# A change to a kernel

A Trainium2 kernel in raw Bass. Each change is traced through the code before it is run; then its result is given, and at the end why.

## The inputs

From the reference program:

~~~python
D_MODEL = 1024
BATCH = 1
SEQ = 512
DEPTH = 1
D_MIX = D_MODEL
D_CONV = D_MIX // 2
CONV_GROUPS = 8
CONV_GROUP_DIM = D_CONV // CONV_GROUPS
CONV_WIDTH = 3
GDN_HEADS = 4
GDN_HEAD_DIM = (D_MIX - D_CONV) // GDN_HEADS
GDN_WIDTH = GDN_HEADS * GDN_HEAD_DIM
GDN_CONV_WIDTH = 4
GDN_CHUNK = 64
D_FF = 2816
NORM_EPS = 1e-6
D_IN_PROJ = 3 * D_CONV + 4 * GDN_WIDTH + 2 * GDN_HEADS
DEPTH_2 = 2
N_A_LAYERS = DEPTH_2 // 2
N_B_LAYERS = DEPTH_2 - N_A_LAYERS
MEM_LEN = 256
MEM_HEADS = 4
MEM_HEAD_DIM = 64
MEM_W = MEM_HEADS * MEM_HEAD_DIM
MIX_W = D_MODEL
MAIN_W = MIX_W - MEM_W
GLA_HEADS = 4
GLA_DV = MAIN_W // GLA_HEADS
GLA_DK = GLA_DV // 2
GLA_RANK = 16
GLA_GATE_NORM = 16.0
GLA_CHUNK = 16
NSA_HEADS = 12
NSA_GROUPS = 4
NSA_HEAD_DIM = MAIN_W // NSA_HEADS
NSA_REP = NSA_HEADS // NSA_GROUPS
CMP_BLOCK = 32
CMP_STRIDE = 16
CMP_HIDDEN = 128
SEL_BLOCK = 64
SEL_TOPK = 16
WINDOW = 512
Q_BLOCK = 64
REL_BUCKETS = 32
REL_MAX_DIST = 128
FFN_DIM = 2816
EPS = 1e-6
def setup_inputs(seed=0):
    out = dict(first_inputs(seed))
    for name, value in second_inputs(seed + 1).items():
        if name != "x":
            out[name + "_2"] = value
    return out
def setup_inputs(seed=0):
    import zlib
    import numpy as np
    out = dict(_drawn_inputs(seed))
    spreads = {}
    factors = {'gdn_A_log': 2.868,
     'gdn_dt_bias': 8.0,
     'gdn_out_norm': 3.243,
     'norm_mix_2': 4.145,
     'norm_mem_2': 8.0,
     'norm_ffn_2': 4.966,
     'conv_b_2': 8.0,
     'gla_b_gate_2': 8.0,
     'gla_out_norm_2': 8.0,
     'kv_norm_2': 8.0,
     'cmp_pos_2': 16.49,
     'cmp_b1_2': 64.0,
     'cmp_b2_2': 200.0,
     'final_norm_2': 22.635,
     'rel_bias_2': 3.527}
    for name, (base, spread) in spreads.items():
        noise = np.random.default_rng([zlib.crc32(name.encode()), seed]).standard_normal(out[name].shape)
        drawn = base * np.exp(spread * noise) if base else spread * noise
        out[name] = jnp.asarray(drawn.astype(out[name].dtype))
    for name, factor in factors.items():
        out[name] = (out[name] * factor).astype(out[name].dtype)
    return out
~~~

## The kernel

This version passes the check below. Parts that the changes do not touch are left out, as marked.

~~~python
import concourse.bass as bass
import numpy as np
from concourse import mybir
from contextlib import ExitStack
ALU = mybir.AluOpType
ACT = mybir.ActivationFunctionType
AX = mybir.AxisListType.X
F32 = mybir.dt.float32
F32R = mybir.dt.float32r
I32 = mybir.dt.int32
P = 128
S = 512
D = 1024
KD = D // P
TT = S // P
# ... lines 16 to 24 left out
class Dense:
    def __init__(self, name, iters, panels, tiles, xs, need, by_rows=False, segments=None):
        self.name, self.iters, self.panels, self.tiles, self.xs, self.need = name, iters, panels, tiles, xs, need
        self.split = len(xs) == 2
        self.segments = segments or []
        if segments:
            return
        if by_rows:
            end = len(panels) - 1
            self.segments = [(len(tiles) - 1, j) for j in range(end)] + [(t, end) for t in range(len(tiles))]
            return
        for t, tile in enumerate(tiles):
            for j in sorted({term[0] for term in tile["terms"]}):
                self.segments.append((t, j))
# ... lines 39 to 41 left out
        self.stages = {s.name: s for s in stages}
        n, splits, segments, landed = 0, 0, 0, [0] * SLOTS
        evac = {"act": 0, "dve": 0}
# ... lines 45 to 52 left out
            s.before = {t["bank"]: bank_last[t["bank"]] for t in s.tiles if t["bank"] in bank_last}
            for t, tile in enumerate(s.tiles):
                bank_last[tile["bank"]] = (tile["by"], self.evac(s, s.iters - 1, t))
# ... lines 56 to 80 left out
    def evac(self, s, i, t):
        e = s.tiles[t]["by"]
        return CREDIT_EV + s.evac0[e] + i * s.evac_step[e] + sum(x["by"] == e for x in s.tiles[:t + 1])
# ... lines 84 to 96 left out
def build(nc, A, out):
    with ExitStack() as ctx:
        sems = {}
        def sem(name):
            if name not in sems:
                sems[name] = ctx.enter_context(nc.semaphore(name))
            return sems[name]
# ... lines 104 to 106 left out
        xH = sb("xH", [P, KD, S], F32R)
        xL = sb("xL", [P, KD, S], F32R)
# ... lines 109 to 111 left out
        xHf = xH[:].bitcast(F32)
        par = sb("par", [P, NPAR])
        ident = sb("ident", [P, P])
        ones = sb("ones", [P, P])
# ... lines 116 to 121 left out
        rstd = sb("rstd", [P, S])
        xn = sq
        gain4 = sb("gain4", [P, KD])
        rcol = sb("rcol", [P, TT])
# ... lines 126 to 142 left out
        bank = [ctx.enter_context(nc.psum_tensor(f"bank{b}", [P, S], F32)) for b in range(8)]
        def panel(w, k, c0, cols, step=0, row0=0, nrow=P, first=0, pitch=None):
            def src(i):
                at = c0 + i * step if step else c0
                return w[row0:row0 + k * nrow, bass.ds(at, cols)].rearrange("(k p) n -> p k n", p=nrow)
            return (nrow, first, (k, cols, pitch), src)
        def features(b, j, cols, at, width=P, k=KD, nk=P, x0=0, by="dve"):
            return {"bank": b, "rows": width, "cols": S, "token": False, "by": by,
                    "terms": [(j, nk, q * cols + at, width, x0 + q) for q in range(k)]}
# ... lines 152 to 156 left out
            tiles = [{"bank": m, "rows": P, "cols": S, "token": False, "by": "dve",
                      "terms": [(f, P, m * P, P, f) for f in range(NF)]} for m in range(KD)]
# ... lines 159 to 179 left out
        def xfill(k):
            return ("x_ready", sum(XFILL[:k + 1]))
# ... lines 182 to 184 left out
        stages = ffn(0, A["ffn1_w_in"][0], A["ffn1_w_out"][0], 0)
# ... lines 186 to 222 left out
        w_kv, w_nsa = A["w_kv_shared_2"], A["nsa_w_in_2"][0]
        def head_pair(t):
            first = t + 3 * (t // 3)
            return [panel(w_nsa, KD, 64 * (first + 3 * half), 64, first=64 * half, pitch=P) for half in range(2)]
        stages += [
            mem_stage(1),
            Dense("kv_f", 1, [[panel(w_kv, KD, c + P * u, P)] for c in (0, 256, 512, 1024) for u in range(2)],
                  [features(t % 4, t, P, 0) for t in range(8)],
                  (xH, xL), xfill(7)),
# ... lines 232 to 243 stand in the diff
        nc_block = ctx.enter_context(nc.Block())
        def xbase(f):
            return sum(XFILL[:f])
        def h_from(name):
            s = plan.stages[name]
            n = len(s.tiles)
            return lambda k: (sem("evac_dve"), plan.evac(s, k // n, k % n))
# ... lines 251 to 265 left out
                            sp.wait_ge(sem("pe_segment"), plan.used(*before))
# ... lines 267 to 291 left out
                act.wait_ge(sem("pe_segment"), plan.used(*before))
# ... lines 293 to 314 left out
        def lo_first(dve, name):
            split_lo(dve, plan.stages[name], 0, 0)
        def lo_ahead(dve, s, i, j):
            if not isinstance(i, int):
                split_lo(dve, *plan.ahead(s, i, j, 1))
            elif s.panel0 + i * len(s.panels) + j + 1 < plan.panels:
# ... lines 321 to 327 stand in the diff
                return
# ... lines 329 to 335 left out
        def dense_pe(pe, name, between=None, after={}):
# ... lines 337 to 343 left out
            else:
                p = plan.order[plan.order.index(s) - 1]
                pe.wait_ge(sem("evac_dve"), plan.evac(p, p.iters - 1, len(p.tiles) - 1))
# ... lines 347 to 350 left out
            def body(i):
                seen = -1
                for t, tile in enumerate(s.tiles):
                    acc = bank[tile["bank"]]
                    earlier = [u for u in range(t) if s.tiles[u]["bank"] == tile["bank"]]
                    later = [u for u in range(t, len(s.tiles)) if s.tiles[u]["bank"] == tile["bank"]]
                    if earlier:
                        pe.wait_ge(sem("evac_" + s.tiles[earlier[-1]]["by"]), plan.evac(s, i, earlier[-1]))
                    elif peeled and isinstance(i, int) and i == 0:
                        if tile["bank"] in s.before:
                            pe.wait_ge(sem("evac_" + s.before[tile["bank"]][0]), s.before[tile["bank"]][1])
                    elif s.iters > 1:
                        pe.wait_ge(sem("evac_" + s.tiles[later[-1]]["by"]), plan.evac(s, i - 1, later[-1]))
# ... lines 364 to 383 left out
                                last.then_inc(sem("pe_segment"), 1)
# ... lines 385 to 400 left out
                            last.then_inc(sem("pe_segment"), 1)
# ... lines 402 to 407 left out
        def dense_act(act, name, evac, between=None, late=0, hook=None, extra={}):
            s = plan.stages[name]
            def body(i):
                fixed = isinstance(i, int)
                for j in range(len(s.panels)):
                    if s.split:
                        split_ahead(act, s, i, j)
                    wait = late if fixed and i == 0 else 0
                    if wait and j + 1 == wait:
                        hook()
                    for t, tile in enumerate(s.tiles):
                        end = max(term[0] for term in tile["terms"])
                        if end == j and j + 1 >= wait or end < j and j + 1 == wait:
                            evac(act, s, i, t)
                    if fixed and (i, j) in extra:
                        extra[i, j]()
            turns(act, s, body, late > 0, between)
        def dense_dve(dve, name, evac, between=None, late=0, hook=None, extra={}):
            s = plan.stages[name]
            def body(i):
                fixed = isinstance(i, int)
                for j in range(len(s.panels)):
                    if s.split:
                        lo_ahead(dve, s, i, j)
                    wait = late if fixed and i == 0 else 0
                    if wait and j + 1 == wait:
                        hook()
                    for t, tile in enumerate(s.tiles):
                        end = max(term[0] for term in tile["terms"])
                        if end == j and j + 1 >= wait or end < j and j + 1 == wait:
                            evac(dve, s, i, t)
                    if fixed and (i, j) in extra:
                        extra[i, j]()
            turns(dve, s, body, late > 0, between)
# ... lines 442 to 449 left out
                act.wait_ge(sem("pe_segment"), plan.used(s, 0, f - 4))
# ... lines 451 to 483 left out
                pe.wait_ge(sem("x_ready"), xbase(5) + f + 1)
# ... lines 485 to 497 left out
                        last.then_inc(sem("pe_segment"), 1)
# ... lines 499 to 515 left out
                        last.then_inc(sem("pe_segment"), 1)
# ... lines 517 to 528 left out
                act.wait_ge(sem("evac_dve"), plan.evac(s, i, t))
                nc.scalar.activation(sg[:, t, :], sg[:, t, :], ACT.Silu).then_inc(sem("silu"), 1)
        def up_evac_dve(dve, s, i, t):
            dve.wait_ge(sem("pe_segment"), plan.full(s, i, t))
# ... lines 533 to 535 left out
                nc.vector.tensor_tensor(sg[:, t, :], bank[t][:], rstd[:], ALU.mult).then_inc(sem("evac_dve"), 1)
                return
            nc.vector.tensor_tensor(g[:, bass.ds(2 * i + t - 2, 1), :], one(bank[t][:]), one(rstd[:]), ALU.mult)\
              .then_inc(sem("evac_dve"), 1)
# ... lines 540 to 542 left out
                    dve.wait_ge(sem("evac_dve"), plan.evac(s, i, u + 2))
# ... lines 544 to 546 left out
            def evac(dve, s, i, t):
                dve.wait_ge(sem("pe_segment"), plan.full(s, i, t))
                h = hT[:, bass.ds(len(s.tiles) * i + t, 1), :]
                b = bank[s.tiles[t]["bank"]][:].rearrange("p (o s) -> p o s", o=1)
                nc.vector.scalar_tensor_tensor(out=h, in0=b, scalar=scale, in1=h, op0=ALU.mult, op1=ALU.add)\
                  .then_inc(sem("evac_dve"), 1)
# ... lines 553 to 566 left out
                                           op0=ALU.mult, op1=ALU.subtract).then_inc(sem("x_ready"), 1)
# ... lines 568 to 602 left out
        def norm_pe(pe, r):
            pe.wait_ge(sem("sq_added"), 7 * r + 7)
            pe.matmul(bank[6 if r == 4 else 7][:], ones[:], rstd2 if r == 4 else rstd[:], start=True, stop=True)\
              .then_inc(sem("sq_summed"), 1)
        def norm_dve(dve, r):
            dve.wait_ge(sem("rms"), 2 * r + 2)
# ... lines 609 to 614 left out
        def rcol_dve(dve, b, n):
            dve.wait_ge(sem("rcol_turned"), n)
            nc.vector.tensor_copy(rcol[:], b[:, 0:TT]).then_inc(sem("rcol"), 1)
        def column(name, k=0):
            c = PAR_AT[name][0] + k
            return par[:, c:c + 1]
# ... lines 621 to 640 left out
        def turn(pe, o, i, k=P):
            return pe.transpose(o, i, ident[0:k, 0:k])
# ... lines 643 to 663 left out
            dve.sem_inc(sem("evac_dve"), CREDIT_EV)
            dve.sem_inc(sem("pe_segment"), CREDIT_PE)
# ... lines 666 to 709 left out
            dve.wait_ge(sem("pe_segment"), plan.full(s, 0, 0))
            nc.vector.tensor_tensor(ab[:, 0, :], bank[0][0:4, :], rstd[0:4], ALU.mult)
            nc.vector.tensor_tensor(ab[:, 1, :], bank[0][32:36, :], rstd[32:36], ALU.mult).then_inc(sem("evac_dve"), 1)
# ... lines 713 to 745 left out
            dve.wait_ge(sem("pe_segment"), plan.full(s, i, t))
            nc.vector.tensor_tensor(U[:, u, :], bank[s.tiles[t]["bank"]][:], rstd[:], ALU.mult)\
              .then_inc(sem("evac_dve"), 1)
        def stage_end(name):
            s = plan.stages[name]
            ends = {}
            for t, tile in enumerate(s.tiles):
                ends[tile["by"]] = plan.evac(s, s.iters - 1, t)
            return [(sem("evac_" + by), v) for by, v in ends.items()]
        def wait_all(eng, pairs):
            for p in pairs:
                eng.wait_ge(*p)
# ... lines 758 to 776 left out
            return (sem("evac_dve"), plan.evac(s, 0, t))
# ... lines 778 to 1058 left out
                      .then_inc(sem("x_ready"), 1)
# ... lines 1060 to 1077 left out
                      .then_inc(sem("x_ready"), 1)
# ... lines 1079 to 1270 left out
                        pe.wait_ge(sem("evac_dve"), plan.evac(s, 0, t - 4))
# ... lines 1272 to 1277 left out
                    pe.wait_ge(sem("x_ready"), xbase(2) + x + 1)
# ... lines 1279 to 1284 left out
                last.then_inc(sem("pe_segment"), 1)
# ... lines 1286 to 1336 left out
        def copy_out(eng, by, dst, src, scale=1.0):
            if by == "act":
                nc.scalar.activation(dst, src, ACT.Copy, scale=scale).then_inc(sem("evac_act"), 1)
            else:
                nc.vector.tensor_copy(dst, src).then_inc(sem("evac_dve"), 1)
        def evac_scaled(place, by):
            def evac(dve, s, i, t):
                if s.tiles[t]["by"] != "dve":
                    return
                dve.wait_ge(sem("pe_segment"), plan.full(s, i, t))
                dst, nrow, ncol, scale = place(i, t)
                src, mult = bank[s.tiles[t]["bank"]][0:nrow, 0:ncol], by[0:nrow]
                if len(dst.shape) == 3:
                    src, mult = one(src), one(mult)
                scaled(dst, src, scale, mult).then_inc(sem("evac_dve"), 1)
            return evac
        def evac_tokens(place, n):
            def evac(act, s, i, t):
                if s.tiles[t]["by"] != "act":
                    return
                if t == 0:
                    act.wait_ge(sem("rcol"), n)
                act.wait_ge(sem("pe_segment"), plan.full(s, i, t))
                dst, nrow, ncol, _ = place(i, t)
                nc.scalar.activation(dst, bank[s.tiles[t]["bank"]][0:nrow, 0:ncol], ACT.Copy,
                                     scale=rcol[:, t % TT:t % TT + 1]).then_inc(sem("evac_act"), 1)
            return evac
        def evac_to(by, place):
            def evac(eng, s, i, t):
                if s.tiles[t]["by"] != by:
                    return
                eng.wait_ge(sem("pe_segment"), plan.full(s, i, t))
                dst, nrow, ncol, scale = place(i, t)
                src = bank[s.tiles[t]["bank"]][0:nrow, 0:ncol]
                if len(dst.shape) == 3:
                    src = src.rearrange("p (o s) -> p o s", o=1)
                copy_out(eng, by, dst, src, scale)
# ... lines 1374 to 1380 left out
        NROUND = 4
        def mem_round_pe(pe, l, r):
            if r < NROUND:
                j, tp = divmod(r, 2)
# ... lines 1385 to 1390 stand in the diff
                        at = (2 * tp + t) * P
# ... lines 1392 to 1395 left out
            if 1 <= r <= NROUND:
# ... lines 1397 to 1402 stand in the diff
                    for t in range(2):
# ... lines 1404 to 1409 left out
            if r >= 2:
                q = r - 2
# ... lines 1412 to 1417 stand in the diff
                        for half in range(2):
                            c = 64 * (2 * j + half)
                            last = pe.matmul(bank[2 + j][64 * half:64 * half + 64, at:at + P],
                                             memV[:, k, c:c + 64],
# ... lines 1422 to 1431 stand in the diff
                for half in range(2):
                    act.wait_ge(sem("m_max"), 2 * n + half + 1)
                    if n >= 2:
                        act.wait_ge(sem("m_turned"), 2 * (n - 1))
                    for t in range(2):
                        u = 2 * half + t
                        nc.scalar.activation(mem_p[:, 4 * (r % 2) + u, :], bank[4 + half][:, t * M:(t + 1) * M],
                                             ACT.Exp, bias=mstat[:, r % 2, 0, u:u + 1], scale=0.125,
                                             accum_out=mstat[:, r % 2, 1, u:u + 1]).then_inc(sem("m_exp"), 1)
            if r >= 1:
                q = r - 1
                n = NROUND * l + q
                for half in range(2):
                    act.wait_ge(sem("m_turned"), 2 * n + half + 1)
                    if n >= 2:
                        act.wait_ge(sem("m_out"), n - 1)
                    nc.scalar.activation(mem_pt[:, 2 * (q % 2) + half, :], bank[6 + half][:], ACT.Copy)\
                      .then_inc(sem("m_pt"), 1)
        def mem_out_act(act, l, place):
# ... lines 1451 to 1460 stand in the diff
            for half in range(2):
# ... lines 1462 to 1478 left out
        def mem_out_dve(dve, l, base, place, hi):
            dve.wait_ge(sem("m_out"), NROUND * (l + 1))
            for j in range(2):
# ... lines 1482 to 1491 stand in the diff
        gq = region(0)[0:GDK].rearrange("p (h s) -> p h s", s=S)
# ... lines 1493 to 1513 left out
        def gate_pe(pe):
            pe.wait_ge(*stage_end("gla_rest")[0])
# ... lines 1516 to 1640 left out
            act.wait_ge(sem("evac_dve"), plan.evac(s, 0, 4 * half + 3))
# ... lines 1642 to 1707 left out
              .then_inc(sem("x_ready"), 1)
# ... lines 1709 to 1718 left out
            act.wait_ge(sem("evac_dve"), plan.evac(s, i, t))
# ... lines 1720 to 1745 left out
        def conv_evac_dve(dve, s, i, t):
            before = not isinstance(i, int) or i > 0
            dve.wait_ge(sem("pe_segment"), plan.full(s, i, t))
            if not isinstance(i, int) or conv_index(s, i):
                dve.wait_ge(sem("cv_tail"), 4 * conv_index(s, i) - 3 + t)
            nc.vector.tensor_tensor(us[:, t, :], bank[t][:], rstd[:], ALU.mult).then_inc(sem("evac_dve"), 1)
# ... lines 1752 to 1761 left out
        aq = region(0, 2)[:, 0:3072].rearrange("p (t s) -> p t s", s=S)
        misc = region(1)
        gates = misc[:, 1024:1168].rearrange("p (t c) -> p t c", c=36)
        kcT = misc[:, 1200:1262].rearrange("p (g n) -> p g n", n=31)
        vc = misc[0:31, 1280:1536].rearrange("p (g d) -> p g d", d=64)
        gates_t = region(11)[0:36, 0:S]
        hid = misc[:, 1536:1784].rearrange("p (j g n) -> p j g n", j=2, n=31)
# ... lines 1769 to 1772 left out
        cw2 = misc[:, 1920:2048].rearrange("p (j d) -> p j d", j=2)
        pre = region(2).rearrange("p (t s) -> p t s", s=S)
        pre2 = region(12).rearrange("p (t s) -> p t s", s=S)
# ... lines 1776 to 1780 left out
        w1 = [region(9, 2).rearrange("p (q n) -> p q n", n=P), region(7, 2).rearrange("p (q n) -> p q n", n=P)]
# ... lines 1782 to 1784 left out
        b2 = sb("b2", [P, 1 + 64])
        NCMP, AH = 31, 12
# ... lines 1787 to 1789 left out
        def kv_place(i, t):
            return (pre if t < 4 else ak)[:, t % 4, :], P, S, 1.0
        def kvt_place(i, t):
            j, tile = divmod(t, TT)
            return av[:, j, tile, :], P, 256, 1.0
# ... lines 1795 to 1808 stand in the diff
        def bucket_ranges():
# ... lines 1810 to 1814 left out
        def rel_sp(sp):
            sp.wait_ge(*stage_end("ffn2_down")[0])
            sp.dma_start(tbl, A["rel_bias_2"]).then_inc(sem("nsa_small"), 16)
            for j in range(2):
                sp.dma_start(pos[:, j, :], A["cmp_pos_2"][j]).then_inc(sem("nsa_small"), 16)
                sp.dma_start(cw2[:, j, :], A["cmp_w2_2"][j]).then_inc(sem("nsa_small"), 16)
                sp.dma_start(b2[64 * j:64 * j + 64, 0:1], A["cmp_b2_2"][0].rearrange("(p o) -> p o", o=1))\
                  .then_inc(sem("nsa_small"), 16)
            sp.dma_start(b2[0:1, 1:65], A["cmp_b2_2"][1:2]).then_inc(sem("nsa_small"), 16)
        def w1_sp(sp, j):
            if j == 0:
                sp.wait_ge(sem("mem_dve"), 26)
            else:
                wait_all(sp, stage_end("mem1_kv"))
            for half in range(2):
                sp.dma_start(w1[j][64 * half:64 * half + 64], A["cmp_w1_2"][j].rearrange("(q d) n -> d q n", d=64))\
                  .then_inc(sem("w1_landed"), 16)
# ... lines 1832 to 1841 left out
        def table_pool(pool):
            for p in range(NPAIR):
                if p == 0:
                    pool.wait_ge(sem("rel_first"), 32)
                    pool.wait_ge(sem("c_dve"), 2)
                elif p == 1:
                    pool.wait_ge(sem("rel_rest"), 32 * (NPAIR - 1))
                    pool.wait_ge(sem("m_out"), 2 * NROUND)
# ... lines 1850 to 1855 left out
        def rel_pe(pe):
            pe.wait_ge(sem("nsa_small"), 16 * 8)
            wait_all(pe, stage_end("ffn2_down"))
            turn(pe, bank[4][0:AH, 0:32], tbl, 32)
            for j in range(2):
                for half in range(2):
                    f = slice(64 * half, 64 * half + 64)
                    last = pe.matmul(bank[4][f, 32 * j + 32:32 * j + 64], pos[:, j, :], ident[0:32, 0:32], start=True, stop=True)
            last.then_inc(sem("small_turned"), 1)
        def small_dve(dve):
            dve.wait_ge(sem("small_turned"), 1)
            nc.vector.tensor_copy(tblT, bank[4][0:AH, 0:32]).then_inc(sem("small_t"), 1)
            nc.vector.tensor_copy(posT, bank[4][:, 32:96].rearrange("p (j n) -> p j n", j=2))\
              .then_inc(sem("small_t"), 1)
        def rel_dve(dve, first, end):
            if first == 0:
                dve.wait_ge(sem("small_t"), 2)
                nc.vector.memset(relrow[:, 512:1024], NEG).then_inc(sem("rel_row"), 1)
# ... lines 1874 to 1907 stand in the diff
                for t in (2 * j, 2 * j + 1):
                    last = nc.vector.tensor_tensor(o[:, t, :].rearrange("p (n q) -> p n q", q=16),
# ... lines 1910 to 1932 stand in the diff
            return slice(64 * half, 64 * half + 64)
# ... lines 1934 to 1937 left out
        def scores_pe(pe, m):
            p, t = items[m]
# ... lines 1940 to 1953 stand in the diff
                    f = lower_upper(u)
                    last = pe.matmul(bank[SCORES[2 * br + u]][:, 0:n], aq[f, p, t * P:(t + 1) * P],
# ... lines 1956 to 1973 left out
        def out_pe(pe, q):
# ... lines 1975 to 1977 left out
            if t is None:
                if p >= 2:
                    pe.wait_ge(sem("x_ready"), xbase(9) + 2 + 2 * (p - 1))
# ... lines 1981 to 1983 left out
            else:
                for br in range(2):
                    for k in range(t + 1):
                        for u in range(2):
                            g = 2 * (p // 3) + u
                            at = 1024 * u + 512 * br + k * P
                            last = pe.matmul(o[u][:, t * P:(t + 1) * P], av[:, br, k, 64 * g:64 * g + 64],
                                             ptb[q % 2][:, at:at + P], start=False,
# ... lines 1992 to 1999 stand in the diff
                    scores_pe(pe, m)
# ... lines 2001 to 2006 left out
        def cmp_view(ap, pitch):
            return ap.rearrange("p (v c) -> p v c", c=pitch)[:, :, 0:NCMP]
        def steps(ap):
            return bass.AP(ap.tensor, ap.offset, [list(ap.ap[0]), [P, TT], [16, NCMP]])
        def max_dve(dve, m):
            p, t = items[m]
            st, pb = nstat[:, m % 3], pbuf[m % 3]
            if m >= 3:
                dve.wait_ge(sem("n_turned"), 2 * parts(m - 2))
            dve.wait_ge(sem(f"tab{p % 2}"), 32 * (p // 2 + 1))
# ... lines 2017 to 2023 stand in the diff
                nc.vector.tensor_reduce(st[:, 0, :], pv, AX, ALU.max).then_inc(sem("n_raw"), 1)
# ... lines 2025 to 2028 left out
                nc.vector.tensor_tensor(pv, pv, st[:, 1, :].unsqueeze(2).broadcast_to([P, 8, NCMP]), ALU.add)\
# ... lines 2030 to 2044 left out
        def scale_dve(dve, q):
# ... lines 2046 to 2070 left out
            for br in range(2):
                for u in range(2):
                    x = slice(1024 * u + 512 * br, 1024 * u + 512 * br + P * (t + 1))
                    last = nc.vector.tensor_scalar(pb[:, x], pb[:, x], st[:, 3, 2 * u + br:2 * u + br + 1], None,
                                                   ALU.mult)
            last.then_inc(sem("n_scaled"), 1)
        def attend_dve(dve):
# ... lines 2078 to 2083 stand in the diff
                    rest_dve(dve, items[m - 3][0])
        def rest_dve(dve, p):
            for u in range(2):
                h = pair_head(p, u)
                f = lower_upper(h % 2)
                dve.wait_ge(sem("x_hi"), xbase(9) + 2 + 2 * p + u + 1)
                nc.vector.tensor_tensor(xL[f, h // 2, :], out_bank(p)[f, :], xHf[f, h // 2, :], ALU.subtract)\
                  .then_inc(sem("x_ready"), 1)
        def exp_act(act, m):
            p, t = items[m]
            st, pb = nstat[:, m % 3], pbuf[m % 3]
            act.wait_ge(sem("n_max"), m + 1)
            if t is None:
                nc.scalar.activation(pb[:, 0:8 * NCMP], pb[:, 0:8 * NCMP], ACT.Exp).then_inc(sem("n_exp"), 1)
# ... lines 2098 to 2214 left out
        def matmuls_done(name):
            s = plan.stages[name]
            return (sem("pe_segment"), plan.full(s, s.iters - 1, len(s.tiles) - 1))
# ... lines 2218 to 2230 left out
        def _(act):
# ... lines 2232 to 2261 left out
            dense_act(act, "gla_k", nothing,
                      extra={(0, 0): lambda: mem_round_act(act, 0, 2), (0, 1): lambda: mem_round_act(act, 0, 3),
                             (0, 2): lambda: mem_round_act(act, 0, 4),
                             (0, 3): lambda: (mem_out_act(act, 0, m_hi), level_exp_act(act, 0))})
            dense_act(act, "gla_v", evac_tokens(v_place, 1),
                      extra={(0, 2 * j): lambda j=j: (level_exp_act(act, 2 * j + 1), level_exp_act(act, 2 * j + 2))
                             for j in range(3)})
            dense_act(act, "gla_g", nothing,
                      extra={(0, 1): lambda: level_exp_act(act, 7), (0, 3): lambda: level_exp_act(act, 8),
                             (0, 5): lambda: gg_act(act, 0)})
            gg_act(act, 1)
            dense_act(act, "gla_out", nothing,
                      extra={(0, 0): lambda: (go_squares_act(act), go_roots_act(act)),
# ... lines 2275 to 2277 left out
            dense_act(act, "ffn2_up", conv_evac_act, lambda: (mem_norm_act(act, 1), g_first_act(act, 2)),
                      late=4, hook=lambda: rstd_act(act, 5))
            down_act(act, 2)
            fill_act(act, 7, 6, h_from("ffn2_down"))
# ... lines 2282 to 2296 stand in the diff
            dense_act(act, "ffn3_up", conv_evac_act, lambda: g_first_act(act, 3), late=4, hook=lambda: rstd_act(act, 7))
            down_act(act, 3)
# ... lines 2299 to 2303 left out
        def _(dve):
# ... lines 2305 to 2337 left out
            dense_dve(dve, "gla_v", nothing,
                      extra={(0, 2 * j): lambda j=j: (level(2 * j), level(2 * j + 1)) for j in range(3)})
            dense_dve(dve, "gla_g", evac_scaled(lambda i, t: (gg[:, t, :], 96, S, 1.0), rstd2),
                      extra={(0, 0): lambda: (level_mul_dve(dve, 6), level_sub_dve(dve, 7)),
# ... lines 2342 to 2346 left out
            dense_dve(dve, "gla_out", nothing,
                      extra={(0, 0): lambda: (go_norm_dve(dve, 0), go_norm_dve(dve, 1)),
# ... lines 2349 to 2353 left out
            dense_dve(dve, "ffn2_up", conv_evac_dve, lambda: g_first_dve(dve, 2), late=4, hook=lambda: norm_dve(dve, 5),
                      extra={(0, 1): lambda: mem_turn_dve(dve, 1)})
            conv_end_dve(dve, "ffn2_up")
# ... lines 2357 to 2372 stand in the diff
                x_lo(dve, 10, k)
            dense_dve(dve, "ffn3_up", conv_evac_dve, lambda: g_first_dve(dve, 3), late=4, hook=lambda: norm_dve(dve, 7))
            conv_end_dve(dve, "ffn3_up")
            down_dve(dve, 3, 1.0, None)
            norm_dve(dve, 8)
            result_dve(dve)
        @nc_block.tensor
        def _(pe):
# ... lines 2381 to 2387 left out
            dense_pe(pe, "ffn1_up", lambda: mem_sum_pe(pe, 0),
                     after={2: lambda: (pe.wait_ge(sem("mem_dve"), 4), norm_pe(pe, 2))})
# ... lines 2390 to 2392 left out
            dense_pe(pe, "gla_q", after={0: lambda: (rcol_pe(pe, rstd2, bank[3], stage_end("gla_rest")), gate_pe(pe)),
                                         1: lambda: (wait_all(pe, stage_end("mem0_kv")), pe.wait_ge(sem("gate_dve"), NH),
# ... lines 2395 to 2398 left out
            pe.wait_ge(sem("x_ready"), xbase(5) + 2)
            dense_pe(pe, "gla_v", after={2 * n + 1: lambda n=n: level_pe(pe, n + 1) for n in range(6)})
            dense_pe(pe, "gla_g", after={1: lambda: level_pe(pe, 7), 3: lambda: level_pe(pe, 8), 5: lambda: level_pe(pe, 9)})
            gla_main_pe(pe)
            gla_out_pe(pe)
            dense_pe(pe, "ffn2_up", lambda: mem_sum_pe(pe, 1),
                     after={0: lambda: (wait_all(pe, stage_end("gla_out")), mem_turn_pe(pe, 1)),
# ... lines 2406 to 2420 stand in the diff
            down_pe(pe, 3)
            norm_pe(pe, 8)
# ... lines 2423 to 2438 left out
~~~

## The check

Each version is built for the chip and then run in the instruction-level simulator with its race detector on. The run must end, and the outputs must be finite and agree with the reference within bounds. A version can fail by a data race, a semaphore race, a deadlock, NaN or inf, wrong values, a read of memory that it has not written, or a refusal by the build. The simulator fills memory that was never written with NaN and refuses most reads of bytes that still belong to an earlier tile.

## Change 1, to the kernel above

~~~diff
--- before.py
+++ after.py
@@ -232,12 +232,12 @@
             Dense("kv_t", 1, [p for c in (768, 1280) for p in halves_of(w_kv, c, 256)],
                   [tokens(t, 2 * j, 256, t, by="act") for j in range(2) for t in range(TT)],
                   (xH, xL), xfill(7)),
+            Dense("nsa_g", 1, [[panel(w_nsa, KD, 768, 36)]] + [[panel(w_nsa, KD, 804 + P * u, P)] for u in range(2)],
+                  [features(0, 0, 36, 0, width=36)] +
+                  [features(1 - t, 1 + t, P, 0) for t in range(2)], (xH, xL), xfill(8)),
             Dense("nsa_q", 1, [head_pair(t) for t in range(6)],
-                  [features(t % 4, t, P, 0) for t in range(6)],
+                  [features((1, 0)[t % 2], t, P, 0) for t in range(6)],
                   (xH, xL), xfill(8)),
-            Dense("nsa_g", 1, [[panel(w_nsa, KD, 768, 36)]] + [[panel(w_nsa, KD, 804 + P * u, P)] for u in range(2)],
-                  [features(2, 0, 36, 0, width=36)] +
-                  [features(t, 1 + t, P, 0) for t in range(2)], (xH, xL), xfill(8)),
             out_stage("nsa_out", A["w_out_2"][1], 9)]
         stages += ffn(3, A["w_up_2"][1], A["w_down_2"][1], 10)
         plan = Plan(stages)
@@ -321,7 +321,7 @@
                 q = plan.ahead(s, i, j, 1)
                 if q[0].split:
                     split_lo(dve, *q)
-        GRADUAL = ("ffn0_up", "mix_ba", "ffn1_up", "gla_rest", "ffn2_up", "kv_f", "nsa_q", "ffn3_up")
+        GRADUAL = ("ffn0_up", "mix_ba", "ffn1_up", "gla_rest", "ffn2_up", "kv_f", "nsa_g", "ffn3_up")
         def turns(eng, s, body, first, between):
             if s.iters == 1:
                 body(0)
@@ -1385,6 +1385,9 @@
                 n = NROUND * l + r
                 if n:
                     pe.wait_ge(sem("m_exp"), 4 * n)
+                if n == NROUND:
+                    wait_all(pe, stage_end("mem1_kv") + stage_end("nsa_g"))
+                    pe.wait_ge(sem("c_hid"), 4)
                 for t in range(2):
                     for half in range(2):
                         f = slice(64 * half, 64 * half + 64)
@@ -1397,6 +1400,8 @@
                 q = r - 1
                 n = NROUND * l + q
                 pe.wait_ge(sem("m_diag"), 4 * n + 4)
+                if n == NROUND:
+                    pe.wait_ge(sem("gates"), 1)
                 for half in range(2):
                     if n:
                         pe.wait_ge(sem("m_pt"), 2 * (n - 1) + half + 1)
@@ -1412,6 +1417,8 @@
                 j, tp = divmod(q, 2)
                 n = NROUND * l + q
                 pe.wait_ge(sem("m_pt"), 2 * n + 2)
+                if n == NROUND:
+                    pe.wait_ge(sem("c_dve"), 2)
                 for t in range(2):
                     at = (2 * tp + t) * P
                     for k in range(2):
@@ -1422,10 +1429,6 @@
                                              mem_pt[:, 2 * (q % 2) + half, (2 * t + k) * P:(2 * t + k + 1) * P],
                                              start=k == 0, stop=k == 1)
                 last.then_inc(sem("m_out"), 1)
-        def mem_attn_pe(pe, first_wait):
-            wait_all(pe, first_wait)
-            for r in range(NROUND + 2):
-                mem_round_pe(pe, 1, r)
         def mem_round_act(act, l, r):
             if r < NROUND:
                 n = NROUND * l + r
@@ -1451,10 +1454,6 @@
             for j in range(2):
                 act.wait_ge(sem("m_out"), NROUND * l + 2 * j + 2)
                 nc.scalar.activation(place[:, j, :], bank[2 + j][:], ACT.Copy).then_inc(sem("x_hi"), 1)
-        def mem_attn_act(act):
-            for r in range(NROUND + 1):
-                mem_round_act(act, 1, r)
-            mem_out_act(act, 1, xH[:, 6:8, :])
         def mem_round_dve(dve, l, r):
             n = NROUND * l + r
             st = mstat[:, r % 2]
@@ -1482,10 +1481,6 @@
                 dve.wait_ge(sem("x_hi"), base + j + 1)
                 nc.vector.tensor_tensor(place[:, j, :], bank[2 + j][:], hi[:, j, :], ALU.subtract)\
                   .then_inc(sem("x_ready"), 1)
-        def mem_attn_dve(dve):
-            for r in range(NROUND):
-                mem_round_dve(dve, 1, r)
-            mem_out_dve(dve, 1, xbase(9), xL[:, 6:8, :], xHf[:, 6:8, :])
         p96 = sb("p96", [96, 6])
         gate_up = sb("gate_up", [16, 384])
         GDK, GDV, NH = 96, 192, 4
@@ -1795,14 +1790,15 @@
         def aq_place(i, t):
             return aq[:, t, :], P, S, 0.125
         def gates_pe(pe):
-            pe.wait_ge(*stage_end("nsa_g")[0])
-            wait_all(pe, stage_end("nsa_q"))
+            g = plan.stages["nsa_g"]
+            pe.wait_ge(sem("evac_dve"), plan.evac(g, 0, 0))
+            pe.wait_ge(sem("c_hid"), 4)
             for t in range(TT):
-                last = turn(pe, bank[3][:, 36 * (3 - t):36 * (3 - t) + 36], gates_t[:, t * P:(t + 1) * P], 36)
+                last = turn(pe, bank[7][:, 36 * (3 - t):36 * (3 - t) + 36], gates_t[:, t * P:(t + 1) * P], 36)
             last.then_inc(sem("gates_turned"), 1)
         def gates_act(act):
             act.wait_ge(sem("gates_turned"), 1)
-            nc.scalar.activation(gates, bank[3][:, 0:144].rearrange("p (t c) -> p t c", c=36), ACT.Sigmoid)\
+            nc.scalar.activation(gates, bank[7][:, 0:144].rearrange("p (t c) -> p t c", c=36), ACT.Sigmoid)\
               .then_inc(sem("gates"), 1)
         def nsa_g_place(i, t):
             return (gates_t, 36, S, 1.0) if t == 0 else (memQ[:, t - 1, :], P, S, 1.0)
@@ -1874,34 +1870,38 @@
             for b, (lo, hi) in list(enumerate(bucket_ranges()))[first:end]:
                 nc.vector.tensor_scalar(relrow[:, 511 - hi:512 - lo], ones[0:AH, 0:1].broadcast_to([AH, hi - lo + 1]),
                                         tblT[:, b:b + 1], None, ALU.mult).then_inc(sem("rel_row"), 1)
-        def cmp_pe(pe):
-            pe.wait_ge(sem("w1_landed"), 64)
-            pe.wait_ge(sem("pre"), 4)
-            wait_all(pe, stage_end("nsa_q") + stage_end("nsa_g"))
-            for j in range(2):
-                for q in range(32):
-                    for half in range(2):
-                        f = slice(64 * half, 64 * half + 64)
-                        x = (pre if q < 16 else pre2)[f, 2 * j:2 * j + 2, q:q + 16 * (NCMP - 1) + 1:16]
-                        last = pe.matmul(bank[1 + 4 * j + half][:, 0:2 * NCMP].rearrange("p (g n) -> p g n", g=2),
-                                         w1[j][f, q, :], x, start=q == 0, stop=q == 31)
-                        if q == 31:
-                            last.then_inc(sem("c_pe"), 1)
-            pe.wait_ge(sem("gates"), 1)
-            for j in range(2):
-                pe.wait_ge(sem("c_hid"), 2 * j + 2)
-                for g in range(4):
-                    if j == 0:
-                        last = pe.matmul(bank[3][64 * (g % 2):64 * (g % 2) + 64, (g // 2) * NCMP:(g // 2 + 1) * NCMP],
-                                         cw2[:, 0, :], hid[:, 0, g, :], start=True, stop=True)
-                    else:
-                        o = bank[4][0:NCMP, 64 * g:64 * g + 64]
-                        pe.matmul(o, hid[:, 1, g, :], cw2[:, 1, :], start=True, stop=False)
-                        last = pe.matmul(o, ones[0:1, 0:NCMP], b2[0:1, 1:65], start=False, stop=True)
-                last.then_inc(sem("c_pe"), 1)
+        def cmp_pe(pe, n):
+            j = n // 4
+            if n == 0:
+                pe.wait_ge(sem("w1_landed"), 64)
+                pe.wait_ge(sem("small_t"), 2)
+            if n == 4:
+                pe.wait_ge(sem("rcol"), 2)
+            pe.wait_ge(sem("pre"), 2 * j + 2)
+            for q in range(8 * (n % 4), 8 * (n % 4) + 8):
+                for half in range(2):
+                    f = slice(64 * half, 64 * half + 64)
+                    x = (pre if q < 16 else pre2)[f, 2 * j:2 * j + 2, q:q + 16 * (NCMP - 1) + 1:16]
+                    last = pe.matmul(bank[4 + 2 * j + half][:, 0:2 * NCMP].rearrange("p (g n) -> p g n", g=2),
+                                     w1[j][f, q, :], x, start=q == 0, stop=q == 31)
+                    if q == 31:
+                        last.then_inc(sem("c_pe"), 1)
+        def cmp_end_pe(pe, j):
+            if j == 0:
+                wait_all(pe, stage_end("kv_t"))
+            pe.wait_ge(sem("c_hid"), 2 * j + 2)
+            for g in range(4):
+                if j == 0:
+                    last = pe.matmul(bank[2][64 * (g % 2):64 * (g % 2) + 64, (g // 2) * NCMP:(g // 2 + 1) * NCMP],
+                                     cw2[:, 0, :], hid[:, 0, g, :], start=True, stop=True)
+                else:
+                    o = bank[3][0:NCMP, 64 * g:64 * g + 64]
+                    pe.matmul(o, hid[:, 1, g, :], cw2[:, 1, :], start=True, stop=False)
+                    last = pe.matmul(o, ones[0:1, 0:NCMP], b2[0:1, 1:65], start=False, stop=True)
+            last.then_inc(sem("c_pe"), 1)
         def pos_dve(dve, j):
             if j == 0:
-                wait_all(dve, stage_end("kv_f"))
+                dve.wait_ge(sem("evac_dve"), plan.evac(plan.stages["kv_f"], 0, 3))
                 dve.wait_ge(sem("small_t"), 2)
             for u, o in ((1, pre2), (0, pre)):
                 p16 = posT[:, j, 16 * u:16 * u + 16].unsqueeze(1).broadcast_to([P, S // 16, 16])
@@ -1910,23 +1910,24 @@
                                                    pre[:, t, :].rearrange("p (n q) -> p n q", q=16), p16, ALU.add)
                 last.then_inc(sem("pre"), 1)
                 dve.wait_ge(sem("pre"), 2 * j + 2 - u)
-        def cmp_dve(dve):
+        def cmp_keys_dve(dve):
             dve.wait_ge(sem("c_pe"), 5)
-            nc.vector.tensor_scalar(kcT[:], bank[3][:, 0:2 * NCMP].rearrange("p (g n) -> p g n", n=NCMP),
+            nc.vector.tensor_scalar(kcT[:], bank[2][:, 0:2 * NCMP].rearrange("p (g n) -> p g n", n=NCMP),
                                     b2[:, 0:1], None, ALU.add).then_inc(sem("c_dve"), 1)
+        def cmp_values_dve(dve):
             dve.wait_ge(sem("c_pe"), 6)
-            nc.vector.tensor_copy(vc[:], bank[4][0:NCMP, 0:256].rearrange("p (g d) -> p g d", d=64))\
+            nc.vector.tensor_copy(vc[:], bank[3][0:NCMP, 0:256].rearrange("p (g d) -> p g d", d=64))\
               .then_inc(sem("c_dve"), 1)
-        def cmp_act(act):
-            for j in range(2):
-                for half in range(2):
-                    act.wait_ge(sem("c_pe"), 2 * j + half + 1)
-                    nc.scalar.activation(hid[:, j, half:4:2, :], bank[1 + 4 * j + half][:, 0:2 * NCMP]
-                                         .rearrange("p (g n) -> p g n", n=NCMP), ACT.Silu,
-                                         bias=column("cmp_b1_2", j)).then_inc(sem("c_hid"), 1)
+        def cmp_act(act, j):
+            for half in range(2):
+                act.wait_ge(sem("c_pe"), 2 * j + half + 1)
+                nc.scalar.activation(hid[:, j, half:4:2, :], bank[4 + 2 * j + half][:, 0:2 * NCMP]
+                                     .rearrange("p (g n) -> p g n", n=NCMP), ACT.Silu,
+                                     bias=column("cmp_b1_2", j)).then_inc(sem("c_hid"), 1)
         NPAIR = AH // 2
         items = [(p, t) for p in range(NPAIR) for t in (None, 0, 1, 2, 3)]
         SCORES = (0, 1, 3, 4)
+        COARSE = (0, 4)
         def pair_head(p, u):
             return p + 3 * (p // 3) + 3 * u
         def lower_upper(half):
@@ -1940,14 +1941,18 @@
             if m:
                 pe.wait_ge(sem("n_raw"), m)
             if t is None:
+                pe.wait_ge(sem("evac_dve"), plan.evac(plan.stages["nsa_q"], 0, p))
                 for v in range(TT):
                     for u in range(2):
                         f = lower_upper(u)
-                        last = pe.matmul(bank[u][:, 32 * v:32 * v + NCMP], aq[f, p, (3 - v) * P:(4 - v) * P],
+                        last = pe.matmul(bank[COARSE[u]][:, 32 * v:32 * v + NCMP], aq[f, p, (3 - v) * P:(4 - v) * P],
                                          kcT[f, p // 3, :], start=True, stop=True)
                         if v == TT - 1:
                             last.then_inc(sem("n_scores"), 1)
                 return
+            if m == 1:
+                wait_all(pe, stage_end("nsa_q"))
+                pe.wait_ge(sem("x_ready"), xbase(9) + 2)
             n = P * (t + 1)
             for br in range(2):
                 for u in range(2):
@@ -1992,8 +1997,6 @@
                                              stop=t == 3 and br == 1 and k == t, skip_group_check=True)
             last.then_inc(sem("n_out"), 1)
         def attend_pe(pe):
-            wait_all(pe, stage_end("nsa_q") + stage_end("nsa_g"))
-            pe.wait_ge(sem("x_ready"), xbase(9) + 2)
             pe.wait_ge(sem("c_dve"), 2)
             for m in range(len(items) + 3):
                 if m < len(items):
@@ -2017,7 +2020,7 @@
             if t is None:
                 for u in range(2):
                     dve.wait_ge(sem("n_scores"), 2 * m + u + 1)
-                    nc.vector.tensor_tensor(cmp_view(pb[:, 124 * u:124 * u + 124], NCMP), cmp_view(bank[u][:, 0:128], 32),
+                    nc.vector.tensor_tensor(cmp_view(pb[:, 124 * u:124 * u + 124], NCMP), cmp_view(bank[COARSE[u]][:, 0:128], 32),
                                             steps(tab[p % 2][:, u, 31:]), ALU.add).then_inc(sem("n_add"), 1)
                 dve.wait_ge(sem("n_add"), 2 * p + 2)
                 pv = pb[:, 0:8 * NCMP].rearrange("p (v c) -> p v c", c=NCMP)
@@ -2078,6 +2081,8 @@
             for m in range(len(items) + 3):
                 if m < len(items):
                     max_dve(dve, m)
+                if m == 0:
+                    mem_out_dve(dve, 1, xbase(9), xL[:, 6:8, :], xHf[:, 6:8, :])
                 if 1 <= m <= len(items):
                     scale_dve(dve, m - 1)
                 if m >= 3 and items[m - 3][1] == 3:
@@ -2282,15 +2287,15 @@
             split_first(act, "kv_f")
             dense_act(act, "mem1_kv", evac_to("act", mem_place))
             dense_act(act, "kv_f", nothing, extra={(0, 1): lambda: rstd_act(act, 6)})
-            dense_act(act, "kv_t", evac_tokens(kvt_place, 2))
+            dense_act(act, "kv_t", evac_tokens(kvt_place, 2), extra={(0, 3): lambda: cmp_act(act, 0)})
             act.wait_ge(*matmuls_done("kv_t"))
             for k in range(KD):
                 x_hi(act, 8, k, h_from("ffn2_down")(k))
-            dense_act(act, "nsa_q", nothing)
-            dense_act(act, "nsa_g", nothing)
-            gates_act(act)
-            cmp_act(act)
-            mem_attn_act(act)
+            dense_act(act, "nsa_g", nothing, extra={(0, 0): lambda: cmp_act(act, 1)})
+            dense_act(act, "nsa_q", nothing, extra={(0, 0): lambda: gates_act(act),
+                                                    **{(0, r + 1): lambda r=r: mem_round_act(act, 1, r) for r in range(5)}})
+            act.wait_ge(*matmuls_done("nsa_q"))
+            mem_out_act(act, 1, xH[:, 6:8, :])
             attend_act(act)
             dense_act(act, "nsa_out", nothing)
             refill_act(act, 10, 7, "nsa_out")
@@ -2357,16 +2362,17 @@
             down_dve(dve, 2, 1.0, 7, {2 + k: lambda k=k: mem_norm_dve(dve, 1, k) for k in range(KD)})
             lo_first(dve, "kv_f")
             dense_dve(dve, "mem1_kv", evac_to("dve", mem_place))
-            dense_dve(dve, "kv_f", evac_scaled(kv_place, rstd[:]), late=2, hook=lambda: norm_dve(dve, 6))
-            dense_dve(dve, "kv_t", nothing, extra={(0, 0): lambda: (rcol_dve(dve, bank[7], 2), small_dve(dve)),
-                                                   (0, 1): lambda: pos_dve(dve, 0), (0, 2): lambda: pos_dve(dve, 1)})
+            dense_dve(dve, "kv_f", evac_scaled(kv_place, rstd[:]), late=2, hook=lambda: norm_dve(dve, 6),
+                      extra={(0, 5): lambda: small_dve(dve), (0, 6): lambda: pos_dve(dve, 0)})
+            dense_dve(dve, "kv_t", nothing, extra={(0, 0): lambda: (rcol_dve(dve, bank[7], 2), pos_dve(dve, 1)),
+                                                   **{(0, j): lambda j=j: rel_dve(dve, 11 * j - 11, 11 * j)
+                                                      for j in range(1, 4)}})
             for k in range(KD):
                 x_lo(dve, 8, k)
+            dense_dve(dve, "nsa_g", evac_scaled(nsa_g_place, rstd[:]),
+                      extra={(0, 1): lambda: cmp_keys_dve(dve), (0, 2): lambda: cmp_values_dve(dve)})
             dense_dve(dve, "nsa_q", evac_scaled(aq_place, rstd[:]),
-                      extra={(0, j): lambda j=j: rel_dve(dve, 8 * j, 8 * j + 8) for j in range(4)})
-            dense_dve(dve, "nsa_g", evac_scaled(nsa_g_place, rstd[:]))
-            cmp_dve(dve)
-            mem_attn_dve(dve)
+                      extra={(0, r): lambda r=r: mem_round_dve(dve, 1, r) for r in range(NROUND)})
             attend_dve(dve)
             dense_dve(dve, "nsa_out", residual(1.0))
             for k in range(KD):
@@ -2406,15 +2412,11 @@
                             2: lambda: (pe.wait_ge(sem("mem_dve"), 17), norm_pe(pe, 5))})
             down_pe(pe, 2)
             dense_pe(pe, "mem1_kv")
-            dense_pe(pe, "kv_f", after={0: lambda: norm_pe(pe, 6)})
+            dense_pe(pe, "kv_f", after={0: lambda: norm_pe(pe, 6), 4: lambda: rel_pe(pe)})
             rcol_pe(pe, rstd[:], bank[7], [(sem("rms"), 14)])
-            rel_pe(pe)
-            dense_pe(pe, "kv_t")
-            dense_pe(pe, "nsa_q")
-            dense_pe(pe, "nsa_g")
-            gates_pe(pe)
-            cmp_pe(pe)
-            mem_attn_pe(pe, stage_end("mem1_kv") + stage_end("nsa_q") + stage_end("nsa_g") + [(sem("c_dve"), 2)])
+            dense_pe(pe, "kv_t", after={t: lambda t=t: cmp_pe(pe, t) for t in range(8)})
+            dense_pe(pe, "nsa_g", after={0: lambda: cmp_end_pe(pe, 0), 1: lambda: cmp_end_pe(pe, 1), 2: lambda: gates_pe(pe)})
+            dense_pe(pe, "nsa_q", after={r: lambda r=r: mem_round_pe(pe, 1, r) for r in range(NROUND + 2)})
             attend_pe(pe)
             dense_pe(pe, "nsa_out")
             dense_pe(pe, "ffn3_up", after={2: lambda: norm_pe(pe, 7)})
~~~

### Trace

1. Hunks in order.
 - Stages: `nsa_g` moves before `nsa_q`. Its banks become 0, 1, 0; `nsa_q` banks become 1,0,1,0,1,0.
 - `GRADUAL`: `nsa_q` is replaced by `nsa_g`.
 - `mem_round_pe`: three waits are added at n == 4 (`mem1_kv`/`nsa_g` ends with `c_hid` 4; `gates` 1; `c_dve` 2). The `mem_attn_*` wrappers go.
 - `gates_pe`/`gates_act`: bank 3 becomes bank 7, with new waits.
 - `cmp_pe` is cut into eight pieces on banks 4..7. `cmp_end_pe` uses banks 2 and 3. `pos_dve` waits only for `kv_f` tile 3.
 - `cmp_dve` and `cmp_act` are split; the `c_pe` numbers are kept.
 - `COARSE = (0, 4)` replaces banks 0, 1 for coarse scores. `scores_pe` gets a wait per pair, and further waits at m == 1.
 - `attend_pe` loses its stage waits. `attend_dve` calls `mem_out_dve` at m == 0.
 - The act, DVE and PE programs interleave these pieces in `kv_f`, `kv_t`, `nsa_g`, `nsa_q`.

2. Compression hidden layer. `cmp_pe` n = 0..3 writes banks 4 and 5, n = 4..7 writes banks 6 and 7. Is bank 4 free of `rel_pe`'s transposes? n = 0 waits `small_t` 2, the second of the two DVE copies out of bank 4. Is bank 7 free of the `rcol` transposes? n = 4 waits `rcol` 2, raised by the copy of that bank. `pre` is 2 after `pos_dve(0)` and 4 after `pos_dve(1)`, which matches `2 * j + 2`. `c_pe` runs 1,2 (n = 3), 3,4 (n = 7), 5, 6 (`cmp_end_pe`), in PE order. The readers wait 1..4, 5 and 6.

3. Could `kv_t` stall? DVE at (0,0) runs `rcol_dve`, then `pos_dve(1)`. PE has issued `rcol_pe` before `kv_t`, so neither needs a later PE instruction. `cmp_act(act, 0)` sits at panel 3, after the act evacuations of tiles 4..7, and PE reaches n = 3 without it. The place where SP issues `w1_sp` is left out, so `w1_landed` 64 cannot be placed.

4. `rel_dve` ranges are now 0..11, 11..22, 22..33. The slice ends at 32 buckets, so each is written once, and `first == 0` still makes the memset. The count on `rel_row` is unchanged. The base of `relrow` is left out.

5. Banks 2 and 3. `cmp_end_pe(0)` waits for the end of `kv_t`, whose last act evacuation covers banks 0..3 in act order. For j = 1, PE is past that wait. `c_hid` 2 and 4 come from act in `kv_t` and at `nsa_g` (0,0). PE does not need an `nsa_g` evacuation of act to go on, so this step has no cycle.

6. `gates_pe` writes bank 7 after `c_hid` 4, which is raised after act read bank 7. `gates_t` is covered by `plan.evac(g, 0, 0)`. The later transposes into banks 6 and 7 wait `gates` 1. Scores in banks 4 and 5 wait `c_hid` 4. Outputs in banks 2 and 3 wait `c_dve` 2. The three removed first waits of `mem_attn_pe` are replaced, except for the end of `nsa_q`, which matters in step 9.

7. The memory rounds inside `nsa_q`. PE issues tile r, then round r. Round 0 needs `m_exp` 16, already reached by layer 0. DVE evacuates tile 0 and enters `mem_round_dve(1, 0)`; act serves `m_exp` at panel 1. PE round 1 waits `m_exp` 20, whose act work needs only scores of round 0. Middle trip r = 3: `m_exp` 28 concerns rounds to 2, and act reaches it at panel 3. Last: round 4 waits `m_diag` 32, from DVE at panel 3. Round 5 has r >= 2, q = 3, n = 7, and waits `m_pt` 16, from act at panel 5 through `m_turned` 16 (round 4 on PE). The split buffer depth is left out, but PE has finished tile r before each such wait, so a wait on used panel r is met. No cycle shows.

8. `mem_out_act` overwrites xH[:, 6:8] after `matmuls_done("nsa_q")`, so the reads of x by `nsa_q` are over. `mem_out_dve` waits `x_hi` before writing xL. PE's m = 1 waits `xbase(9) + 2`, raised by that call at DVE m = 0. DVE's `max_dve(0)` needs only scores of m = 0, and those do not need m = 1. This order closes.

9. Bank 0 at the seam between `nsa_q` and `attend_pe`. `features((1, 0)[t % 2], ...)` puts tile 5 in bank 0 and tile 4 in bank 1. Tile 5 is evacuated by DVE: `evac_scaled(aq_place, rstd[:])` reads bank 0 at panel 5 after `plan.full(s, 0, 5)`. PE after tile 5 runs round 5, then `attend_pe`, `c_dve` 2, then `scores_pe(pe, 0)`. With m = 0 the `n_raw` wait is skipped. With t None the only wait is `plan.evac(plan.stages["nsa_q"], 0, p)` with p = 0, which is tile 0's evacuation. The matmul then writes `bank[COARSE[0]]`, bank 0, columns 0..126, partitions 0..127.

10. Does anything else order this write after the read of tile 5? The `m_pt` 16 of round 5 goes back to `m_turned` 16 and `m_diag` 32, the latter from `mem_round_dve(1, 3)` at DVE panel 3. DVE's tile 5 read is at panel 5, two panels later. PE's tile 5 had waited for tile 3's evacuation (same bank), not for tile 5's. `c_dve` 2 was reached in `nsa_g`. The wait on the whole of `nsa_q` stands only at `if m == 1`, after the m = 0 matmuls. All lines of `scores_pe` up to the matmul are printed. So PE's write to bank 0 and DVE's read of bank 0 are unordered.

11. Is the overlap real in time? After tile 5's last matmul, PE has eight N = 128 matmuls of round 5 at most, once `m_pt` is met. DVE first does `lo_ahead` for the next stage at j = 5, then a 512-column read from PSUM. The write can fall during or before the read. The Trainium skill (PSUM — Partial Sum Buffer) says a TensorE write and a VectorE read of one bank and quadrant at once raise a collision, and that such accesses need a semaphore by bank. A happens-before detector needs no actual overlap.

12. Remaining places. Bank 4 for COARSE[1]: it was last read by act's exp of a memory round, and `m_diag` 32 had followed that on PE. Later coarse items p >= 1 follow m = 1's `stage_end("nsa_q")`. Their banks 0 and 4 follow `n_raw` of the item before; what covers banks 3 and 4 of SCORES is the same semaphore. Bank 1 (tile 4) is first rewritten at m = 1, after the full wait.

13. Weighing. The chain in step 10 holds on every schedule, as no semaphore edge exists. The SP placement and region bases remain unseen but show no fault. The forecast is a data race on PSUM bank 0, between the DVE evacuation of `nsa_q` tile 5 and the first coarse score matmul on PE. Wrong query values for the last pair would be its consequence.

Verdict before the run: it fails with a data race (chance of passing: 5 in 100).

### Result

The version failed with a data race.

~~~text
PsumBankConflict: PSUM bank conflict (core 0): DVE READ(bank0) and the earlier PE WRITE(bank0) both use PSUM bank 0, partitions 0-31, and nothing orders them: the earlier instruction is PE instruction #8386 and engine DVE is only synchronized with PE instructions through #8377.
Prior Instruction I-14170 :  PE Matmult wait:S[evac_dve]>=244 out=[dt.float32@bank0_set:[[512, 128], [1, 31]]] in=[dt.float32@arena_49_set+3248:[[28672, 64], [1, 31]], dt.float32@arena_49_set+384:[[28672, 64], [1, 128]]] start_tensor_calc=True stop_tensor_calc=True tile_size=(64, 128) tile_position=(0, 0) 
Current Instruction I-5953 : DVE TensorScalarPtr wait:S[pe_segment]>=377 out=[dt.float32@arena_49_set+2560:[[28672, 128], [1, 512]]] in=[dt.float32@bank0_set:[[512, 128], [1, 512]], 0.125, dt.float32@rstd_set:[[512, 128], [1, 512]]] op0=AluOpType.mult reverse0=False op1=AluOpType.mult reverse1=False apply_transpose=False is_tensor_scalar_addr=False is_scalar_tensor_tensor=True is_tensor_tensor_scan=False negate_second_output=False  update:S[evac_dve]++1
~~~

## Trying a fix

Steps 9 and 10 found it: PE I-14170 writes bank 0 after `evac_dve` 244, tile 0's count, reading `aq` at +384. DVE I-5953 evacuates tile 5 to +2560, 5 × 512. A repair must order every `nsa_q` evacuation before the first coarse score.

~~~diff
--- before.py
+++ after.py
@@ -1998,4 +1998,5 @@
             last.then_inc(sem("n_out"), 1)
         def attend_pe(pe):
+            wait_all(pe, stage_end("nsa_q"))
             pe.wait_ge(sem("c_dve"), 2)
             for m in range(len(items) + 3):
~~~

The wait, 249 on `evac_dve`, covers tile 5 in bank 0 and tile 4 in bank 1 before any score. DVE finishes `nsa_q` before `max_dve(dve, 0)`, and round 5 on PE comes before the wait, so no cycle appears. The `x_ready` wait stays at m == 1, since DVE raises it only after m = 0. No count changes. What remains is a fault later in attention that this one hid, perhaps in left-out region bases. Chance of passing: 85 in 100.

The patched version passed the check.

The run confirms that ordering tile 5's evacuation before the coarse write cures the race in the simulator; the patched version was not run on a chip. "must order every `nsa_q` evacuation" is too wide: bank 0 needs tile 5's, and DVE's order brings the rest. The waits per pair and the stage wait at `m == 1` become redundant, so the early start on tile 0 is given up. The `t is None` wait could name tile 5 instead.

## Why change 1 failed

A TensorE write that reuses a PSUM bank must be ordered after the last evacuation from that bank in the quadrants it writes; a wait on the tile whose data is read does not by itself give that order. The simulator's message says that nothing orders the two accesses to bank 0. Before the change, `attend_pe` began with `wait_all(pe, stage_end("nsa_q") + stage_end("nsa_g"))`, and `gates_pe`, `cmp_pe` and `mem_attn_pe` waited for the end of `nsa_q` too. The result on a chip can be wrong too, since the early matmuls can overwrite 124 of the columns 0 to 126 before the copy has read them; this was not run on a chip.

The trace in hindsight. The forecast was right, and steps 9 and 10 decided it.

Three side claims are false.
- Step 6, "The three removed first waits": `mem_attn_pe` was passed four (`mem1_kv`, `nsa_q`, `nsa_g`, `c_dve` 2), of which three are replaced.
- Step 8, `max_dve(0)` "needs only scores of m = 0": it also waits `tab0` at 32.
- Step 12, for banks 3 and 4 "the same semaphore": at m = 1, `n_raw` 1 precedes `mem_out_dve`'s read of bank 3, so `x_ready` at `xbase(9) + 2` protects it.

Steps 3, 4 and 7 left SP placement, the `relrow` base and buffer depth open. The pass of the patched version supports them in the simulator.

To carry over. When a stage-wide wait is replaced by per-tile waits so that the next phase can start early, map each bank that the next phase writes to the last tile evacuated from it, and check that the first write there is ordered after that evacuation, by a wait on it or on something that follows it. A wait on the tile whose data is read is enough only if it also gives that order.
